# Moving the copy of the normalised sample rows from PSUM to SBUF onto another engine in the input-transpose phase

A Trainium2 kernel in raw Bass, reviewed for correctness before it was run.

## The reference

~~~python
import math
import jax
import jax.numpy as jnp
from jax import lax
import numpy as np
D_MODEL = 1024
BATCH = 1
SEQ = 512
DEPTH = 1
DEC_BATCH = 8
DEC_SEQ = 4
PAST_LEN = 2048
PAGE_SIZE = 128
N_HEADS = 8
HEAD_DIM = 64
D_ATTN = N_HEADS * HEAD_DIM
MOBA_BLOCK = 256
MOBA_TOPK = 3
Q_BLOCK = 128
N_GROUPS = 8
D_SGU = 512
GROUP_DIM = D_SGU // N_GROUPS
CHUNK = 128
N_BUCKETS = 32
MAX_DISTANCE = 128
EPS = 1e-6
LN_EPS = 1e-5
SPLIT_POINTS = (D_ATTN, 2 * D_ATTN, 3 * D_ATTN, 4 * D_ATTN, 4 * D_ATTN + D_SGU, 4 * D_ATTN + 2 * D_SGU, 4 * D_ATTN + 3 * D_SGU, 4 * D_ATTN + 3 * D_SGU + D_MODEL)
D_IN_PROJ = 4 * D_ATTN + 3 * D_SGU + 2 * D_MODEL
kernel_name = 'hybrid_moba_gmlp_decode_step'
def rmsnorm(x, g):
    xf = x.astype(jnp.float32)
    y = xf * lax.rsqrt(jnp.mean(xf * xf, axis=-1, keepdims=True) + EPS)
    return (y * g.astype(jnp.float32)).astype(x.dtype)
def layernorm(x, g, b):
    xf = x.astype(jnp.float32)
    mu = jnp.mean(xf, axis=-1, keepdims=True)
    var = jnp.mean(jnp.square(xf - mu), axis=-1, keepdims=True)
    y = (xf - mu) * lax.rsqrt(var + LN_EPS)
    return (y * g.astype(jnp.float32) + b.astype(jnp.float32)).astype(x.dtype)
def rel_bucket(dist):
    max_exact = N_BUCKETS // 2
    d = jnp.maximum(dist, 0)
    df = jnp.maximum(d, 1).astype(jnp.float32)
    log_b = max_exact + (jnp.log(df / max_exact) / math.log(MAX_DISTANCE / max_exact) * (N_BUCKETS - max_exact)).astype(jnp.int32)
    return jnp.where(d < max_exact, d, jnp.minimum(log_b, N_BUCKETS - 1))
def mixer_inputs(x, norm_g, w_in, ln_g, ln_b):
    b, s = x.shape[0], x.shape[1]
    h = rmsnorm(x, norm_g)
    proj = jnp.einsum('bsd,de->bse', h, w_in)
    q, k, v, g_a, u, v_s, g_b, m_a, m_b = jnp.split(proj, SPLIT_POINTS, axis=-1)
    q = q.reshape(b, s, N_HEADS, HEAD_DIM)
    k = k.reshape(b, s, N_HEADS, HEAD_DIM)
    v = v.reshape(b, s, N_HEADS, HEAD_DIM)
    u = jax.nn.gelu(u)
    v_s = layernorm(jax.nn.gelu(v_s), ln_g, ln_b)
    return q, k, v, g_a, u, v_s, g_b, m_a, m_b
def merge_branches(x, attn, sgu, g_a, g_b, m_a, m_b, w_pa, w_pb, w_o):
    b, s = x.shape[0], x.shape[1]
    y_a = attn.reshape(b, s, D_ATTN) * jax.nn.silu(g_a)
    y_b = sgu * jax.nn.silu(g_b)
    mixed = jax.nn.sigmoid(m_a) * jnp.einsum('bse,ed->bsd', y_a, w_pa) + jax.nn.sigmoid(m_b) * jnp.einsum('bse,ed->bsd', y_b, w_pb)
    return x + jnp.einsum('bsd,de->bse', mixed, w_o)
def moba_prompt(q, k, v, rel_table):
    b, s = q.shape[0], q.shape[1]
    n_blk = -(-s // MOBA_BLOCK)
    n_qb = s // Q_BLOCK
    pad = n_blk * MOBA_BLOCK - s
    kb = jnp.pad(k, ((0, 0), (0, pad), (0, 0), (0, 0))).reshape(b, n_blk, MOBA_BLOCK, N_HEADS, HEAD_DIM).transpose(0, 3, 1, 2, 4)
    vb = jnp.pad(v, ((0, 0), (0, pad), (0, 0), (0, 0))).reshape(b, n_blk, MOBA_BLOCK, N_HEADS, HEAD_DIM).transpose(0, 3, 1, 2, 4)
    k_mean = jnp.mean(kb.astype(jnp.float32), axis=3)
    q_pos = jnp.arange(s)
    q_blk = q_pos // MOBA_BLOCK
    gate = jnp.einsum('bshd,bhnd->bhsn', q.astype(jnp.float32), k_mean)
    gate = jnp.where(jnp.arange(n_blk)[None, :] < q_blk[:, None], gate, -jnp.inf)
    n_sel = min(MOBA_TOPK, n_blk)
    _, sel = lax.top_k(gate, n_sel)
    valid = sel < q_blk[None, None, :, None]
    def to_items(a):
        return a.reshape(b, N_HEADS, n_qb, Q_BLOCK, n_sel).transpose(0, 2, 1, 3, 4).reshape(b * n_qb, N_HEADS, Q_BLOCK, n_sel)
    q_items = q.reshape(b * n_qb, Q_BLOCK, N_HEADS, HEAD_DIM)
    b_idx = jnp.repeat(jnp.arange(b), n_qb)
    qb_idx = jnp.tile(jnp.arange(n_qb), b)
    table_t = rel_table.T.astype(jnp.float32)
    offs = jnp.arange(MOBA_BLOCK)
    h_ar = jnp.arange(N_HEADS)[:, None, None]
    scale = HEAD_DIM ** -0.5
    n_k_sel = n_sel * MOBA_BLOCK
    def step(args):
        q_i, sel_i, valid_i, bi, qbi = args
        kb_i = kb[bi]
        vb_i = vb[bi]
        pos_i = qbi * Q_BLOCK + jnp.arange(Q_BLOCK)
        own = (qbi * Q_BLOCK) // MOBA_BLOCK
        k_sel = kb_i[h_ar, sel_i].astype(jnp.float32)
        v_sel = vb_i[h_ar, sel_i].astype(jnp.float32)
        k_own = lax.dynamic_index_in_dim(kb_i, own, axis=1, keepdims=False).astype(jnp.float32)
        v_own = lax.dynamic_index_in_dim(vb_i, own, axis=1, keepdims=False).astype(jnp.float32)
        qf = q_i.astype(jnp.float32) * scale
        sel_pos = sel_i[..., None] * MOBA_BLOCK + offs
        own_pos = own * MOBA_BLOCK + offs
        s_sel = jnp.einsum('qhd,hqnkd->hqnk', qf, k_sel) + table_t[h_ar[..., None], rel_bucket(pos_i[None, :, None, None] - sel_pos)]
        s_sel = jnp.where(valid_i[..., None], s_sel, -jnp.inf).reshape(N_HEADS, Q_BLOCK, n_k_sel)
        s_own = jnp.einsum('qhd,hkd->hqk', qf, k_own) + table_t[:, rel_bucket(pos_i[:, None] - own_pos[None, :])]
        s_own = jnp.where(own_pos[None, None, :] <= pos_i[None, :, None], s_own, -jnp.inf)
        p = jax.nn.softmax(jnp.concatenate([s_sel, s_own], axis=-1), axis=-1)
        out = jnp.einsum('hqk,hqkd->qhd', p[..., :n_k_sel], v_sel.reshape(N_HEADS, Q_BLOCK, n_k_sel, HEAD_DIM)) + jnp.einsum('hqk,hkd->qhd', p[..., n_k_sel:], v_own)
        return out.astype(q.dtype)
    out = lax.map(step, (q_items, to_items(sel), to_items(valid), b_idx, qb_idx))
    return out.reshape(b, s, N_HEADS, HEAD_DIM)
def moba_sample(q, k, v, cache_k, cache_v, layer, page_table, rel_table):
    db, t = q.shape[0], q.shape[1]
    n_pages = page_table.shape[1]
    past = n_pages * PAGE_SIZE
    ppb = MOBA_BLOCK // PAGE_SIZE
    own = past // MOBA_BLOCK
    n_full = own
    r = past - own * MOBA_BLOCK
    q_pos = past + jnp.arange(t)
    table_t = rel_table.T.astype(jnp.float32)
    scale = HEAD_DIM ** -0.5
    qf = q.astype(jnp.float32) * scale
    offs = jnp.arange(MOBA_BLOCK)
    logit_parts = []
    k_loc, v_loc = k, v
    if r > 0:
        own_pages = page_table[:, own * ppb:]
        k_loc = jnp.concatenate([cache_k[layer, own_pages].reshape(db, r, N_HEADS, HEAD_DIM).astype(k.dtype), k], axis=1)
        v_loc = jnp.concatenate([cache_v[layer, own_pages].reshape(db, r, N_HEADS, HEAD_DIM).astype(v.dtype), v], axis=1)
    loc_pos = own * MOBA_BLOCK + jnp.arange(r + t)
    s_loc = jnp.einsum('bthd,bkhd->bhtk', qf, k_loc.astype(jnp.float32)) + table_t[:, rel_bucket(q_pos[:, None] - loc_pos[None, :])][None]
    s_loc = jnp.where(loc_pos[None, None, None, :] <= q_pos[None, None, :, None], s_loc, -jnp.inf)
    if n_full > 0:
        k_full = cache_k[layer, page_table[:, :n_full * ppb]]
        k_mean = jnp.mean(k_full.astype(jnp.float32).reshape(db, n_full, ppb * PAGE_SIZE, N_HEADS, HEAD_DIM), axis=2)
        gate = jnp.einsum('bthd,bnhd->bhtn', q.astype(jnp.float32), k_mean)
        n_sel = min(MOBA_TOPK, n_full)
        _, sel = lax.top_k(gate, n_sel)
        page_idx = sel[..., None] * ppb + jnp.arange(ppb)
        phys = page_table[jnp.arange(db)[:, None, None, None, None], page_idx]
        h6 = jnp.arange(N_HEADS)[None, :, None, None, None, None]
        rows = jnp.arange(PAGE_SIZE)
        n_k_sel = n_sel * MOBA_BLOCK
        k_sel = cache_k[layer, phys[..., None], rows, h6].reshape(db, N_HEADS, t, n_k_sel, HEAD_DIM).astype(jnp.float32)
        v_sel = cache_v[layer, phys[..., None], rows, h6].reshape(db, N_HEADS, t, n_k_sel, HEAD_DIM).astype(jnp.float32)
        sel_pos = (sel[..., None] * MOBA_BLOCK + offs).reshape(db, N_HEADS, t, n_k_sel)
        h4 = jnp.arange(N_HEADS)[None, :, None, None]
        s_sel = jnp.einsum('bthd,bhtkd->bhtk', qf, k_sel) + table_t[h4, rel_bucket(q_pos[None, None, :, None] - sel_pos)]
        p = jax.nn.softmax(jnp.concatenate([s_sel, s_loc], axis=-1), axis=-1)
        out = jnp.einsum('bhtk,bhtkd->bthd', p[..., :n_k_sel], v_sel) + jnp.einsum('bhtk,bkhd->bthd', p[..., n_k_sel:], v_loc.astype(jnp.float32))
    else:
        p = jax.nn.softmax(s_loc, axis=-1)
        out = jnp.einsum('bhtk,bkhd->bthd', p, v_loc.astype(jnp.float32))
    return out.astype(q.dtype)
def sgu_prompt(u, v_n, w_s, b_s):
    b, s = u.shape[0], u.shape[1]
    nc = s // CHUNK
    vg = v_n.reshape(b, nc, CHUNK, N_GROUPS, GROUP_DIM)
    w = jnp.tril(w_s)
    z = jnp.einsum('gts,bcsgd->bctgd', w, vg) + b_s.T[None, None, :, :, None]
    return u * z.reshape(b, s, D_SGU)
def sgu_sample(u, v_n, w_s, b_s):
    b, t = u.shape[0], u.shape[1]
    vg = v_n.reshape(b, t, N_GROUPS, GROUP_DIM)
    w = jnp.tril(w_s[:, :t, :t])
    z = jnp.einsum('gts,bsgd->btgd', w, vg) + b_s[:, :t].T[None, :, :, None]
    return u * z.reshape(b, t, D_SGU)
def setup_inputs(seed: int = 0) -> dict:
    key = jax.random.key(seed)
    ks = jax.random.split(key, 18)
    n_pages = PAST_LEN // PAGE_SIZE
    n_used = DEC_BATCH * n_pages
    n_phys = (5 * n_used) // 4
    nrm = jax.random.normal
    f32 = jnp.float32
    x_prompt = nrm(ks[0], (BATCH, SEQ, D_MODEL), f32)
    x_sample = nrm(ks[1], (DEC_BATCH, DEC_SEQ, D_MODEL), f32)
    cache_k = nrm(ks[2], (DEPTH, n_phys, PAGE_SIZE, N_HEADS, HEAD_DIM), f32)
    cache_v = nrm(ks[3], (DEPTH, n_phys, PAGE_SIZE, N_HEADS, HEAD_DIM), f32)
    page_table = jax.random.permutation(ks[4], n_phys)[:n_used].reshape(DEC_BATCH, n_pages).astype(jnp.int32)
    rel_bias = 0.5 * nrm(ks[5], (N_BUCKETS, N_HEADS), f32)
    norm_g = 1.0 + 0.1 * nrm(ks[6], (DEPTH, D_MODEL), f32)
    w_in = nrm(ks[7], (DEPTH, D_MODEL, D_IN_PROJ), f32) * D_MODEL ** -0.5
    sgu_ln_g = 1.0 + 0.1 * nrm(ks[8], (DEPTH, D_SGU), f32)
    sgu_ln_b = 0.02 * nrm(ks[9], (DEPTH, D_SGU), f32)
    w_s = nrm(ks[10], (DEPTH, N_GROUPS, CHUNK, CHUNK), f32) * CHUNK ** -0.5
    b_s = 1.0 + 0.1 * nrm(ks[11], (DEPTH, N_GROUPS, CHUNK), f32)
    w_pa = nrm(ks[12], (DEPTH, D_ATTN, D_MODEL), f32) * D_ATTN ** -0.5
    w_pb = nrm(ks[13], (DEPTH, D_SGU, D_MODEL), f32) * D_SGU ** -0.5
    w_o = nrm(ks[14], (DEPTH, D_MODEL, D_MODEL), f32) * D_MODEL ** -0.5
    final_norm_g = 1.0 + 0.1 * nrm(ks[15], (D_MODEL,), f32)
    return {'x_prompt': x_prompt, 'x_sample': x_sample, 'cache_k': cache_k, 'cache_v': cache_v,
            'page_table': page_table, 'rel_bias': rel_bias, 'norm_g': norm_g, 'w_in': w_in,
            'sgu_ln_g': sgu_ln_g, 'sgu_ln_b': sgu_ln_b, 'w_s': w_s, 'b_s': b_s,
            'w_pa': w_pa, 'w_pb': w_pb, 'w_o': w_o, 'final_norm_g': final_norm_g}
def reference(x_prompt, x_sample, cache_k, cache_v, page_table, rel_bias, norm_g, w_in, sgu_ln_g, sgu_ln_b, w_s, b_s, w_pa, w_pb, w_o, final_norm_g):
    xp, xs = x_prompt, x_sample
    k_p_rows, v_p_rows, k_s_rows, v_s_rows, sgu_rows = [], [], [], [], []
    for l in range(DEPTH):
        q, k, v, g_a, u, v_n, g_b, m_a, m_b = mixer_inputs(xp, norm_g[l], w_in[l], sgu_ln_g[l], sgu_ln_b[l])
        attn = moba_prompt(q, k, v, rel_bias)
        sgu = sgu_prompt(u, v_n, w_s[l], b_s[l])
        xp = merge_branches(xp, attn, sgu, g_a, g_b, m_a, m_b, w_pa[l], w_pb[l], w_o[l])
        k_p_rows.append(k)
        v_p_rows.append(v)
        q, k, v, g_a, u, v_n, g_b, m_a, m_b = mixer_inputs(xs, norm_g[l], w_in[l], sgu_ln_g[l], sgu_ln_b[l])
        attn = moba_sample(q, k, v, cache_k, cache_v, l, page_table, rel_bias)
        sgu = sgu_sample(u, v_n, w_s[l], b_s[l])
        xs = merge_branches(xs, attn, sgu, g_a, g_b, m_a, m_b, w_pa[l], w_pb[l], w_o[l])
        k_s_rows.append(k)
        v_s_rows.append(v)
        sgu_rows.append(v_n)
    y_prompt = rmsnorm(xp, final_norm_g)
    y_sample = rmsnorm(xs, final_norm_g)
    k_prompt_new = jnp.stack(k_p_rows)
    v_prompt_new = jnp.stack(v_p_rows)
    k_sample_new = jnp.stack(k_s_rows)
    v_sample_new = jnp.stack(v_s_rows)
    sgu_v_sample_new = jnp.stack(sgu_rows)
    return (y_prompt, y_sample, k_prompt_new, v_prompt_new, k_sample_new, v_sample_new, sgu_v_sample_new)
_drawn_inputs = setup_inputs
def setup_inputs(seed=0):
    import zlib
    import numpy as np
    out = dict(_drawn_inputs(seed))
    spreads = {}
    factors = {'cache_k': 3.185, 'cache_v': 2.94, 'sgu_ln_b': 2.893, 'b_s': 2.74}
    for name, (base, spread) in spreads.items():
        noise = np.random.default_rng([zlib.crc32(name.encode()), seed]).standard_normal(out[name].shape)
        drawn = base * np.exp(spread * noise) if base else spread * noise
        out[name] = jnp.asarray(drawn.astype(out[name].dtype))
    for name, factor in factors.items():
        out[name] = (out[name] * factor).astype(out[name].dtype)
    return out
~~~

## The kernel before

This version failed with a data race:

~~~text
PsumBankConflict: PSUM bank conflict (core 0): DVE READ(BK6) and the earlier Activation READ(BK6) both use PSUM bank 6, partitions 0-31, and nothing orders them: the earlier instruction is Activation instruction #19 and engine DVE is only synchronized with Activation instructions through #17. Two engines may not access one 2048-byte PSUM bank within the same 32-partition quadrant at the same time, reads included and whether or not their bytes overlap (here partitions 0-127 on Activation and 0-127 on DVE): the bank is one single-ported RAM per partition and the hardware does not arbitrate. On trn2 the NEFF runs to completion and NRT reports TRAINIUM_NC_ERROR_TYPE_PSUM_COLLISION (NRT_EXEC_COMPLETED_WITH_ERR, code 1004), a colliding read can return corrupted data and a colliding Activation or DVE write is mostly dropped; measured for every pairing of a PE write, an Activation read or write and a DVE read or write in one block, clean across quadrants and across banks. Order the two with a semaphore wait, or put them on different banks. (neuron-cc's scheduler fences such pairs, in a pass concourse does not run; Tile serializes the accesses to each PSUM bank.)
Prior Instruction I-8191 : ACT Activation out=[dt.float32@XS_110_set:[[256, 128], [1, 128]]] in=[dt.float32@BK6_set:[[512, 128], [1, 128]], 0, 1, 0] func=ActivationFunctionType.Copy  update:S[xs_ok]++1
[cut]
~~~

Parts that the change does not touch are left out, as marked.

~~~python
import math
from contextlib import ExitStack
import numpy as np
import concourse.bass as bass
from concourse import mybir
F32 = mybir.dt.float32
F32R = mybir.dt.float32r
I32 = mybir.dt.int32
ALU = mybir.AluOpType
ACT = mybir.ActivationFunctionType
AX = mybir.AxisListType
P = 128
DM = 1024
SEQ = 512
NB = 8
TD = 4
NSR = NB * TD
ROWS = SEQ + NSR
HALF = ROWS // 2
KC = DM // P
NH = 8
HD = 64
DA = NH * HD
PAIRS = DA // P
PAST = 2048
PG = 128
NPG = PAST // PG
PAGES = NB * NPG
TOPK = 3
NBUCK = 32
MAXD = 128
EPS = 1e-6
LN_EPS = 1e-5
UNIT = 8.0
NEG = -1e30
GELU_C = math.sqrt(2.0 / math.pi)
GELU_S = math.sqrt(0.044715)
VLEN = 384
KR = 5
VR_ = 4
KB = 6
N_QKV = 12
T_V = 8
T_GA, T_GMA, T_GV, T_GU, T_GB, T_GMB, T_PB, T_PA, T_WO = 12, 16, 24, 28, 32, 36, 44, 48, 52
COLUMN = (list(range(0, 12)) + list(range(12, 16)) + list(range(28, 36)) + list(range(20, 24))
          + list(range(16, 20)) + list(range(24, 28)) + list(range(36, 44)))
N_TILES = 60
GA, GB, GMA, GU, GV, GMB = 0, 4, 8, 16, 20, 16
PIECES = [(2 * i, 2 * i + 1) for i in range(6)] + [(12,), (13,), (14,), (15,)]
MIXED = [0, 2, 1, 3, 4, 6, 5, 7]
LAG = 20
CLOSE = {28: 132, 29: 133, 30: 134, 31: 137}
EXTRA = 116
STEPS = 144
# ... lines 55 to 66 left out
C_ID, C_SUM, C_OWN, C_PAIR, C_TRI = 0, 128, 256, 260, 262
C_COLS = 326
I_E15, I_ELOC, I_EVEC, I_VMASK, I_LOCM = 0, 512, 640, 1024, 1408
I_COLS = 1664
T_TRIL, T_REP, T_DIAG = 0, 128, 160
T_COLS = 192
# ... lines 73 to 111 left out
def build(nc, x_p, x_s, cache_k, cache_v, page_table, rel_bias, norm_g, w_in, ln_g, ln_b, w_s, b_s, w_pa, w_pb,
          w_o, fin_g, cst, ini, sgc, y_p, y_s, k_p, v_p, k_s, v_s, sgu_s):
    with ExitStack() as ctx:
# ... lines 115 to 122 left out
        def sem(name):
            return ctx.enter_context(nc.semaphore(name))
        x_at = top[0]
        XH = sb("XH", [P, KC, ROWS], F32R)
        XL = sb("XL", [P, KC, ROWS], F32R)
        wraw_at = top[0]
        WRAW = sb("WRAW", [P, 2, KC, 2 * P])
        wh_at = top[0]
        WH = sb("WH", [P, 2, KC, P], F32R)
        wl_at = top[0]
        WL = sb("WL", [P, 2, KC, P], F32R)
        kv_at = top[0]
        KRAW = sb("KRAW", [P, KR, DA])
        KT = sb("KT", [P, KB, PAIRS, P])
        v_at = top[0]
        VRAW = sb("VRAW", [P, VR_, DA])
        qk_at = top[0]
        QT = sb("QT", [P, PAIRS, ROWS])
        KTS = sb("KTS", [P, PAIRS, ROWS])
        VROW = sb("VROW", [P, 4, DA])
        TPH = sb("TPH", [P, NH, 2 * P])
        APX = sb("APX", [P, 2, SEQ])
        APT = sb("APT", [P, 2, SEQ])
        g_at = top[0]
        G = sb("G", [P, 24, ROWS])
        TG = sb("TG", [P, 2, ROWS])
        CST = sb("CST", [P, C_COLS])
        PTB = sb("PTB", [1, PAGES], I32)
        QC = sb("QC", [P, NB, PAIRS, 32])
        LOCS = sb("LOCS", [32, NB, 32])
        B15 = at("B15", [P, P], F32, top[0] - 4 * NB * 32)[96:128, :]
        VS = sb("VS", [P, DA])
        SC = sb("SC", [P, 4 * P])
        PT = sb("PT", [P, 4, P])
        SCL = sb("SCL", [32, 32])
        PLT = sb("PLT", [P, 32])
        OTS = sb("OTS", [P, P])
        ATS = sb("ATS", [P, PAIRS, NSR])
        KP = sb("KP", [P, 2, 4])
        R = sb("R", [P, 24])
        GS = sb("GS", [P, 24])
        CM1 = sb("CM1", [P, 8, 8])
        CM2 = sb("CM2", [P, 8, 8])
        RANK = sb("RANK", [P, 8])
        SEL = sb("SEL", [P, 8])
        BMX = sb("BMX", [P, 16])
        M1 = sb("M1", [P, 1])
        NEGM = sb("NEGM", [P, 1])
        OWN = sb("OWN", [P, 4, 2])
        OWS = sb("OWS", [P, 4])
        EB = sb("EB", [P, 4])
        L2 = sb("L2", [P, 5])
        LT = sb("LT", [P, 1])
        RL = sb("RL", [P, 1])
        LMX0 = sb("LMX0", [P, NB])
        LMX = sb("LMX", [P, NB])
        SS = sb("SS", [P, 16])
        MS = sb("MS", [P, 16])
        RSTD = sb("RSTD", [P, 8])
        NHALF = sb("NHALF", [P, 1])
        NMX = sb("NMX", [P, 2])
        PLS = sb("PLS", [P, 2])
        assert top[0] <= nc.sbuf_usable_end, (top[0], nc.sbuf_usable_end)
        o = g_at
        XR = at("XR", [P, 5, DM], F32, o); o += 5 * DM * 4
        GBC = at("GBC", [P, DM], F32, o); o += DM * 4
        JUNK = at("JUNK", [P, DM], F32, o); o += DM * 4
        INI = at("INI", [NBUCK, I_COLS], F32, o); o += I_COLS * 4
        TAB = at("TAB", [NBUCK, NH], F32, o); o += NH * 4
        TB = at("TB", [NBUCK, TD, P], F32, o); o += TD * P * 4
        VEC = at("VEC", [NH, VLEN], F32, o); o += VLEN * 4
        GROW = at("GROW", [1, DM], F32, o); o += DM * 4
        ONE = at("ONE", [1, P], F32, o); o += P * 4
        XS = at("XS", [P, KC, NSR], F32, o); o += KC * NSR * 4
        PSV = at("PSV", [P, DA], F32, o); o += DA * 4
        assert o <= g_at + 24 * ROWS * 4
        RS = at("RS", [P, 4, 4, P], F32, g_at + GB * ROWS * 4)
        RSS = at("RSS", [NSR, 4, P], F32, g_at + (GMA + 2) * ROWS * 4)
        WV = at("WV", [P, 2, 4, DA], F32, wraw_at)
        VH = at("VH", [P, 2, 2, DA], F32R, wh_at)
        VL = at("VL", [P, 2, 2, DA], F32R, wl_at)
        o = qk_at
        YBH = at("YBH", [P, PAIRS, ROWS], F32R, o); o += PAIRS * ROWS * 4
        YBL = at("YBL", [P, PAIRS, ROWS], F32R, o); o += PAIRS * ROWS * 4
        mh_at = o
        VEX = at("VEX", [P, 8, DA], F32, o)
        VN = at("VN", [P, 4, DA], F32, o); o += 4 * DA * 4
        VNS = at("VNS", [NSR, DA], F32, o); o += DA * 4
        WSR = at("WSR", [P, NH, P], F32, o); o += NH * P * 4
        TZ = at("TZ", [P, 2, PAIRS, P], F32, o - NH * P * 4)
        WST = at("WST", [P, NH, P], F32, o); o += NH * P * 4
        WSB = at("WSB", [NSR, NH, NSR], F32, o); o += NH * NSR * 4
        LNG = at("LNG", [P, DA], F32, mh_at - PAIRS * ROWS * 4)
        LNB = at("LNB", [P, DA], F32, mh_at - PAIRS * ROWS * 4 + DA * 4)
        BSB = at("BSB", [P, PAIRS, P], F32, o)
        SGC = at("SGC", [P, T_COLS], F32, o); o += PAIRS * P * 4
        BST = at("BST", [P, 2, 8], F32, o); o += 64
        assert o <= g_at, (o, g_at)
        MH = at("MH", [P, KC, ROWS], F32R, mh_at)
        ML = at("ML", [P, KC, ROWS], F32R, kv_at)
        assert kv_at + 4 * KC * ROWS <= v_at
        FX = [at(f"FX{r}", [P, DM], F32, (x_at + 8704 + 4096 * r) if r < 2 else (x_at + 17408 + 8704 + 4096 * (r - 2)) if r < 4 else v_at)
              for r in range(5)]
        FG = at("FG", [P, DM], F32, v_at + 4096)
        FJ = at("FJ", [P, DM], F32, g_at + GB * ROWS * 4)
        FT = 16
        BK = [ctx.enter_context(nc.psum_tensor(f"BK{i}", [P, 512], F32)) for i in range(8)]
        SCB, OUT = BK[4], BK[5]
        MB = [BK[0], BK[1], BK[6], BK[7]]
        TX = [BK[i] for i in (4, 5, 6, 7, 3, 1, 4, 5, 6, 7)]
        EARLY = [[BK[0], BK[1]], [BK[2], BK[3]]]
        VB = [BK[0], BK[2], BK[3], BK[1]]
        IDN = CST[:, C_ID:C_ID + P]
        SUM = CST[:, C_SUM:C_SUM + P]
        TRI = CST[:, C_TRI:C_TRI + 64].rearrange("p (n m) -> p n m", n=8)
        vec_d = nc.dram_tensor("vec_scratch", [NH, VLEN], F32, kind="Internal").ap()
# ... lines 239 to 250 left out
        rows_pe, rs_ev, rs_st, qc_ok = sem("rows_pe"), sem("rs_ev"), sem("rs_st"), sem("qc_ok")
        xs_ok, v_pe, v_act, v_dve, vp_pe, vp_ok, vs_pe, vs_ok = (sem(n) for n in ("xs_ok", "v_pe", "v_act", "v_dve", "vp_pe", "vp_ok", "vs_pe", "vs_ok"))
        loc_pe, loc_ok, lmx_pe, lmx_ok = sem("loc_pe"), sem("loc_ok"), sem("lmx_pe"), sem("lmx_ok")
        kt_pe, kt_act, kt_dve, sc_pe = sem("kt_pe"), sem("kt_act"), sem("kt_dve"), sem("sc_pe")
# ... lines 255 to 393 left out
        def _(pe):
# ... lines 395 to 445 left out
            def turn_x(u):
                r, kk = u // 2, u % 2
                n = P if r < 4 else NSR
                wait(pe, xn_ok, r + 1)
                if u >= 6:
                    pe.wait_ge(xt_lo, u - 5)
                for j in range(4):
                    k = 4 * kk + j
                    last = pe.transpose(TX[u][:, j * n:(j + 1) * n], XR[0:n, r, k * P:(k + 1) * P], IDN[0:n, 0:n])
                last.then_inc(xt_pe, 1)
            def rows(n):
# ... lines 457 to 495 left out
            for n in range(2, T_V):
# ... lines 497 to 507 left out
                run(half(n, 1))
            def v_step(n, kk, rr):
                k = 2 * (n - T_V) + kk
                for w, x in ((VH, XH), (VH, XL), (VL, XH)):
                    for r in rr:
                        last = mm(VB[r][:], x[:, k, r * P:(r + 1) * P], w[:, n % 2, kk, :], start=(k == 0 and w is VH and x is XH),
                                  stop=(k == KC - 1 and w is VL))
                return last
            def v_samples(kh):
                for j in range(4):
                    last = mm(BK[6][32 * j:32 * j + 32, :], XS[:, 4 * kh + j, :], WV[:, kh, j, :], start=(kh == 0), stop=(kh == 1))
                last.then_inc(vp_pe, 1)
            pe.wait_ge(tab_ok, 1)
            for n in range(T_V, N_QKV):
                pe.wait_ge(w_lo, n + 1)
                if n == N_QKV - 1:
                    for r in range(4):
                        for kk in range(2):
                            last = v_step(n, kk, (r,))
                        if r < 3:
                            last.then_inc(v_pe, 1)
                    last.then_inc(pj, 2)
                    break
                for kk in range(2):
                    if n == T_V and kk == 0:
                        pe.wait_ge(pj_ev[0], T_V)
                        pe.wait_ge(pj_ev[1], T_V)
                    v_step(n, kk, range(4)).then_inc(pj, 1)
                if n == T_V:
                    rows(T_V - 1)
# ... lines 538 to 543 left out
                if n == T_V + 1:
                    pe.wait_ge(rs_ev, 4)
                    pe.wait_ge(xs_ok, 2)
                    v_samples(0)
                if n == T_V + 2:
# ... lines 549 to 711 left out
                run(fill, 2)
                if t == 0:
                    pe.wait_ge(vp_ok, 1)
                    mm(BK[7][0:NSR, :], CST[:, C_SUM:C_SUM + NSR], PSV[:], start=True, stop=True).then_inc(vs_pe, 1)
                if t % 4 == 0 and 4 <= t <= PAGES:
                    page_scores(t // 4 - 1)
                for q in range(NPG * NB // 4):
                    if t == values_step(q):
                        for v in range(4 * q, 4 * q + 4):
                            page_values(v)
                if t % 16 == 3 and t > 16 and t < 144:
                    turn_probs(t // 16 - 1, t)
                if t % 16 == 4 and t > 16 and t < 144:
                    turn_local(t // 16 - 1, t)
                if t % 16 == 5 and t > 32:
                    turn_out(t // 16 - 2, t)
                if t == 139:
                    turn_out(NB - 1, t)
                if t % 4 == 0 and 20 <= t < 84:
                    prompt_turn(t // 4 - 5)
                if t % 4 == 1 and 21 <= t < 85:
                    prompt_values(t // 4 - 5)
                if t % 4 == 2 and 18 <= t < 82:
                    prompt_scores(t // 4 - 4)
                if t == 87:
                    turn_mixing()
                if t == 89:
                    sample_mixing()
                if t in (90, 92, 94, 96, 98):
                    turn_gated((t - 90) // 2)
                if t in (100, 102, 104, 106, 108):
                    spatial((t - 100) // 2)
                run(fill, 2)
            run(fill, 999)
            def out_rows(u):
                kk, r = u // 5, u % 5
                n = P if r < 4 else NSR
                wait(pe, h_ok, u - 3)
                for j in range(4):
                    last = pe.transpose(BK[4 + u % 4][0:n, j * P:(j + 1) * P], G[:, FT + 4 * kk + j, r * P:r * P + n], IDN)
                last.then_inc(fr_pe, 1)
            pe.wait_ge(mb_ev[0], 8)
            pe.wait_ge(mb_ev[1], 8)
            for n in range(T_WO, N_TILES):
                run(half(n, 0, MH, ML))
                second = half(n, 1, MH, ML)
                if n == T_WO + 4:
                    pe.wait_ge(pj_ev[0], evictions_before(n))
                    pe.wait_ge(pj_ev[1], evictions_before(n))
                    for u in range(5):
                        out_rows(u)
                if n == N_TILES - 1:
                    run(second, 4)
                    pe.wait_ge(pj_ev[0], evictions_before(N_TILES))
                    out_rows(5)
                    out_rows(6)
                run(second)
            pe.wait_ge(pj_ev[1], evictions_before(N_TILES))
            for u in range(7, 10):
                out_rows(u)
        @block.scalar
        def _(act):
            def copy(o, i):
                return act.activation(o, i, ACT.Copy)
            def split_hi(n):
                m = n // 2
                if n == 0:
                    act.wait_ge(w0_ld, 16)
                else:
                    act.wait_ge(w_ld[m % 2], w_need(m))
                wait(act, pj, 3 if n == 2 else matmuls_before(n - 1) if n > 1 else 0)
                if T_V <= n < N_QKV:
                    copy(VH[:, n % 2], WV[:, m % 2, n % 2 * 2:n % 2 * 2 + 2, :]).then_inc(w_hi, 1)
                    return
                copy(WH[:, n % 2], WRAW[:, m % 2, :, n % 2 * P:(n % 2 + 1) * P]).then_inc(w_hi, 1)
            def squares(r):
                n = P if r < 4 else NSR
                act.wait_ge(x_ld[r], 16)
                wait(act, ss_ok, r)
                act.activation(JUNK[0:n], XR[0:n, r, :], ACT.Square, accum_out=SS[0:n, r:r + 1]).then_inc(ss_ok, 1)
            def x_hi(r):
                n = P if r < 4 else NSR
                for kk in range(2):
                    u = 2 * r + kk
                    act.wait_ge(xt_pe, u + 1)
                    copy(XH[:, 4 * kk:4 * kk + 4, r * P:r * P + n], TX[u][:, 0:4 * n].rearrange("p (k n) -> p k n", k=4)).then_inc(xt_hi, 1)
            squares(0)
            act.wait_ge(gbc_pe, 1)
            copy(GBC[:, 512:DM], BK[3][:]).then_inc(gbc_ok, 1)
            squares(1)
            squares(2)
            x_hi(0)
            split_hi(0)
            x_hi(1)
            x_hi(2)
            split_hi(1)
            squares(3)
            squares(4)
            x_hi(3)
            x_hi(4)
            for kk in range(2):
                copy(XS[:, 4 * kk:4 * kk + 4, :], TX[8 + kk][:, 0:4 * NSR].rearrange("p (k n) -> p k n", k=4)).then_inc(xs_ok, 1)
            for h in range(2):
                for n in range(2):
                    act.wait_ge(pj, 2 * h + n + 1)
                    copy(QT[:, n, h * HALF:(h + 1) * HALF], EARLY[n][h][:, 0:HALF]).then_inc(pj_ev[h], 1)
                    if h == 1:
                        split_hi(n + 2)
            for n in range(2, T_V):
                for h in range(2):
                    act.wait_ge(pj, 2 * n + h + 1)
                    cols = slice(h * HALF, (h + 1) * HALF)
                    dst = QT[:, n, cols] if n < 4 else KTS[:, n - 4, cols]
                    copy(dst, BK[h][:, 0:HALF]).then_inc(pj_ev[h], 1)
                split_hi(n + 2)
            for n in range(T_V + 2, N_QKV + 1):
                split_hi(n)
            act.wait_ge(vp_pe, 2)
            copy(PSV[:], BK[6][:]).then_inc(vp_ok, 1)
            act.wait_ge(v_pe, 1)
            copy(VROW[:, 0, :], VB[0][:]).then_inc(pj_ev[0], N_QKV - T_V)
            act.wait_ge(v_pe, 3)
            copy(VROW[:, 2, :], VB[2][:]).then_inc(v_act, 1)
            split_hi(N_QKV + 1)
            def page_out(i):
                act.wait_ge(kt_pe, i + 1)
                wait(act, sc_pe, (i - KB) // 4 + 1)
                copy(KT[:, i % KB], BK[2][:].rearrange("p (c n) -> p c n", c=PAIRS)).then_inc(kt_act, 1)
            def evict(n, h):
                act.wait_ge(pj, 2 * n + h + 1)
                cols = slice(h * HALF, (h + 1) * HALF)
                src = BK[h][:, 0:HALF]
                if T_GA <= n < T_GMA or T_GB <= n < T_GMB:
                    if T_GB <= n < T_GB + 2 and h == 0:
                        act.wait_ge(ge_dve, 14 + 2 * (n - T_GB))
                    act.activation(TG[:, n % 2, cols], src, ACT.Tanh, scale=0.5).then_inc(tg_ok, 1)
                elif n < T_GV:
                    if n == T_GMA and h == 0:
                        act.wait_ge(rs_st, 16 * 10)
                        act.wait_ge(rs_ev, 4)
                    act.activation(G[:, GMA + n - T_GMA, cols], src, ACT.Tanh, scale=0.5).then_inc(pj_ev[h], 1)
                elif n < T_GU:
                    copy(G[:, GV + n - T_GV, cols], src).then_inc(pj_ev[h], 1)
                elif n < T_GB:
                    copy(G[:, GU + n - T_GU, cols], src).then_inc(pj_ev[h], 1)
                else:
                    j = n - T_GMB
                    if j < 4:
                        act.wait_ge(ug_ok, j + 1)
                    else:
                        act.wait_ge(vr_pe, 5)
                    act.activation(G[:, GMB + j, cols], src, ACT.Tanh, scale=0.5).then_inc(pj_ev[h], 1)
            def gelu_square(g):
                n = T_GV + g
                src = G[:, (GV if g < 4 else GU) + g % 4]
                act.wait_ge(pj_ev[0], n + 1)
                act.wait_ge(pj_ev[1], n + 1)
                wait(act, ge_dve, 2 * g - 2)
                act.activation(TG[:, g % 2], src, ACT.Square, scale=GELU_S).then_inc(ge_act, 1)
            def gelu_tanh(g):
                act.wait_ge(ge_dve, 2 * g + 1)
                act.activation(TG[:, g % 2], TG[:, g % 2], ACT.Tanh, scale=GELU_C).then_inc(ge_act, 1)
            def exponentials(b):
                act.wait_ge(eb_ok, b + 1)
                wait(act, lm_pe, b)
                wait(act, pt_pe, b)
                for x in range(4):
                    act.activation(SC[:, x * P:(x + 1) * P], SCB[:, x * P:(x + 1) * P], ACT.Exp, bias=EB[:, x:x + 1], scale=1.0 / UNIT,
                                   accum_out=L2[:, x:x + 1]).then_inc(ex_ok, 1)
                act.activation(SCL[:], LOCS[:, b, :], ACT.Exp, bias=NEGM[0:32, :], scale=1.0 / UNIT, accum_out=L2[0:32, 4:5]).then_inc(ex_ok, 1)
            def probs_out(b):
                act.wait_ge(pt_pe, b + 1)
                copy(PT[:], BK[2][:].rearrange("p (x n) -> p x n", x=4)).then_inc(pt_ev, 1)
            def prompt_exp(i):
                n = (i % 4 + 1) * P
                act.wait_ge(pm_ok, i + 1)
                wait(act, at_pe, i)
                for e in range(2):
                    act.activation(APX[:, e, 0:n], BK[6 + e][:, 0:n], ACT.Exp, bias=NMX[:, e:e + 1], scale=1.0 / UNIT,
                                   accum_out=PLS[:, e:e + 1]).then_inc(ae_ok, 1)
            def prompt_out(i):
                n = (i % 4 + 1) * P
                act.wait_ge(at_pe, i + 1)
                wait(act, av_pe, i)
                copy(APT[:, 0, 0:n], BK[6][:, 0:n]).then_inc(a0_ok, 1)
            def mix_high(m):
                n, x, h = unit_of(PIECES[m][0])
                j = mix_column(mix_tile(n), x)
                cols = slice(h * HALF, (h + len(PIECES[m])) * HALF)
                act.wait_ge(mix_ok, m + 1)
                if m == 0:
                    act.wait_ge(pv_pe, PAGES)
                copy(MH[:, j, cols], G[:, GMA + j, cols]).then_inc(mx_hi, 1)
            for t in range(STEPS):
                n = N_QKV + t // 4
                if t % 16 == 4 and t > 16 and t < 144:
                    probs_out(t // 16 - 1)
                if t % 4 == 0 and 4 <= t <= 128:
                    evict(n - 1, 1)
                    split_hi(n + 1)
                if t % 4 == 2 and t < 128:
                    evict(n, 0)
# ... lines 914 to 918 left out
                    gelu_square((t - 53) // 4)
                if t % 16 == 2 and t > 16 and t < 144:
                    exponentials(t // 16 - 1)
                if t % 4 == 3 and 19 <= t < 83:
                    prompt_exp(t // 4 - 4)
                if t % 4 == 3 and 55 <= t < 87:
                    gelu_tanh((t - 55) // 4)
                if t % 4 == 0 and 20 <= t < 84:
                    prompt_out(t // 4 - 5)
                if t == 111:
                    act.wait_ge(yb_ok, 5)
                    copy(YBH[:], G[:, GB:GB + 4, :]).then_inc(ybh_ok, 1)
                if 133 <= t < 133 + PAIRS:
                    c = t - 133
                    act.wait_ge(av_ev, 16)
                    act.wait_ge(pj, matmuls_before(T_PB))
                    copy(XH[:, c, 0:SEQ], G[:, GA + c, 0:SEQ]).then_inc(yah_ok, 1)
                if t == 141:
                    act.wait_ge(ya_ok, 1)
                    copy(XH[:, 0:4, SEQ:ROWS], G[:, GA:GA + 4, SEQ:ROWS]).then_inc(yah_ok, 1)
            for n in range(T_PA, T_WO):
                split_hi(n + 1)
                if n > T_PA:
                    mix_high(2 * (n - T_PA) - 1)
                mix_high(2 * (n - T_PA))
            for m in range(7, 10):
                mix_high(m)
            def squares_of(r, kk, done):
                n = P if r < 4 else NSR
                act.wait_ge(h_ok, 5 * kk + r + 1)
                wait(act, done, r)
                half = slice(512 * kk, 512 * kk + 512)
                act.activation(FJ[0:n, half], FX[r][0:n, half], ACT.Square, accum_out=SS[0:n, 8 * kk + r:8 * kk + r + 1]).then_inc(done, 1)
            for n in range(T_WO, N_TILES):
                if n + 1 < N_TILES:
                    split_hi(n + 1)
                for h in range(2):
                    if n == N_TILES - 1 and h == 1:
                        squares_of(0, 1, fss_ok)
                    act.wait_ge(pj, matmuls_before(n) + h + 1)
                    copy(G[:, FT + n - T_WO, h * HALF:(h + 1) * HALF], BK[h][:, 0:HALF]).then_inc(pj_ev[h], 1)
                    if n > T_WO + 4 and (n - T_WO - 5) * 2 + h < 5:
                        squares_of((n - T_WO - 5) * 2 + h, 0, fsa_ok)
            for r in range(1, 5):
                squares_of(r, 1, fss_ok)
        @block.vector
        def _(dve):
            chain = [0]
            def link(ins):
                ins.then_inc(dchain, 1)
                chain[0] += 1
                dve.wait_ge(dchain, chain[0])
            def f32(t):
                return t.bitcast(F32)
            def split_lo(n):
                dve.wait_ge(w_hi, n + 1)
                dve.tensor_tensor(WL[:, n % 2], WRAW[:, n // 2 % 2, :, n % 2 * P:(n % 2 + 1) * P], f32(WH[:, n % 2]), ALU.subtract).then_inc(w_lo, 1)
            dve.memset(ONE[:], 1.0).then_inc(zero_ok, 1)
            dve.memset(VS[:], 0.0).then_inc(zero_ok, 1)
            dve.memset(NHALF[:], -0.5).then_inc(zero_ok, 1)
            dve.memset(TB[:], 0.0).then_inc(zero_ok, 1)
            dve.memset(QC[:], 0.0).then_inc(zero_ok, 1)
            dve.memset(PLT[:], 0.0).then_inc(zero_ok, 1)
            dve.memset(L2[:], 0.0).then_inc(zero_ok, 1)
            dve.memset(LMX0[:], 0.0).then_inc(zero_ok, 1)
            dve.wait_ge(zero_ok, 8)
            dve.wait_ge(gbc_pe, 1)
            dve.tensor_copy(GBC[:, 0:512], BK[2][:]).then_inc(gbc_ok, 1)
            def mean_square(r):
                n = P if r < 4 else NSR
                dve.wait_ge(ss_ok, r + 1)
                dve.tensor_scalar(MS[0:n, r:r + 1], SS[0:n, r:r + 1], 1.0 / DM, EPS, ALU.mult, ALU.add).then_inc(ms_ok, 1)
            def normalise(r):
                n = P if r < 4 else NSR
                if r == 0:
                    dve.wait_ge(gbc_ok, 2)
                dve.wait_ge(rstd_ok, r + 1)
                dve.scalar_tensor_tensor(out=XR[0:n, r, :], in0=XR[0:n, r, :], scalar=RSTD[0:n, r:r + 1], in1=GBC[0:n], op0=ALU.mult,
                                         op1=ALU.mult).then_inc(xn_ok, 1)
            def x_lo(r):
                n = P if r < 4 else NSR
                for kk in range(2):
                    u = 2 * r + kk
                    dve.wait_ge(xt_hi, u + 1)
                    dst = slice(r * P, r * P + n)
                    dve.tensor_tensor(XL[:, 4 * kk:4 * kk + 4, dst], TX[u][:, 0:4 * n].rearrange("p (k n) -> p k n", k=4),
                                      f32(XH[:, 4 * kk:4 * kk + 4, dst]), ALU.subtract).then_inc(xt_lo, 1)
            for r in range(3):
                mean_square(r)
                normalise(r)
            x_lo(0)
            x_lo(1)
            x_lo(2)
            dve.wait_ge(w_lo, 1)
            split_lo(1)
            for r in range(3, 5):
                mean_square(r)
                normalise(r)
            x_lo(3)
            x_lo(4)
            dve.wait_ge(ini_ld, 32)
            tab = TAB[:]
            for t in range(TD):
                last = dve.tensor_copy(TB[:, t, t:t + 125:4].rearrange("p (g h) -> p g h", g=4),
                                       bass.AP(tab.tensor, tab.offset, [list(tab.ap[0]), [0, 4], [1, NH]]))
            last.then_inc(tb_ok, 1)
            def rows_out(n):
                i = n - 4
                bp, bs = BK[4 + 2 * (i % 2)], BK[5 + 2 * (i % 2)]
                dve.wait_ge(rows_pe, i + 1)
                dve.tensor_copy(RS[:, n % 4], bp[:].rearrange("p (r n) -> p r n", r=4))
                dve.tensor_copy(RSS[:, n % 4], bs[0:NSR, 0:P]).then_inc(rs_ev, 1)
            for n in range(N_QKV):
                if n < 4:
                    dve.wait_ge(pj_ev[1], n + 1)
                    for e in range(2):
                        rr = slice(e * HD, (e + 1) * HD)
                        last = dve.tensor_copy(QC[rr, :, n, 8 * n + 4 * e:8 * n + 4 * e + 4], QT[rr, n, SEQ:ROWS].rearrange("p (b t) -> p b t", t=TD))
                    last.then_inc(qc_ok, 1)
                if 4 <= n - 1 < T_V:
                    rows_out(n - 1)
                if n == T_V + 1:
                    dve.wait_ge(loc_pe, 1)
                    dve.wait_ge(tab_ok, 1)
                    link(dve.tensor_tensor(LOCS[:], BK[4][0:32, 0:256].rearrange("p (b n) -> p b n", b=NB), LOCS[:], ALU.add))
                    dve.tensor_reduce(LMX0[0:32, :], LOCS[:], AX.X, ALU.max).then_inc(loc_ok, 1)
                if n == N_QKV - 1:
                    dve.wait_ge(lmx_pe, 1)
                    dve.tensor_copy(LMX[:], BK[5][:, 0:NB]).then_inc(lmx_ok, 1)
                    dve.wait_ge(v_pe, 2)
                    dve.tensor_copy(VROW[:, 1, :], VB[1][:]).then_inc(v_dve, 1)
                    dve.wait_ge(pj, matmuls_before(N_QKV))
                    dve.tensor_copy(VROW[:, 3, :], VB[3][:]).then_inc(pj_ev[1], N_QKV - T_V)
                split_lo(n + 2)
                if n == 1:
                    dve.wait_ge(tab_pe, 1)
                    dve.tensor_copy(B15, BK[2][96:128, 0:P])
                    src = BK[3][0:32, 0:32]
                    dve.tensor_tensor(LOCS[:], bass.AP(src.tensor, src.offset, [list(src.ap[0]), [0, NB], [1, 32]]),
                                      INI[:, I_LOCM:I_LOCM + 256].rearrange("p (b n) -> p b n", b=NB), ALU.add)
                    dve.tensor_tensor(VEC[:], BK[3][0:NH, 64:64 + VLEN], INI[0:NH, I_VMASK:I_VMASK + VLEN], ALU.add).then_inc(tab_ok, 1)
            def page_out(i):
                dve.wait_ge(kt_pe, i + 1)
                wait(dve, sc_pe, (i - KB) // 4 + 1)
                dve.tensor_copy(KT[:, i % KB], BK[3][:].rearrange("p (c n) -> p c n", c=PAIRS)).then_inc(kt_dve, 1)
            def silu(n, h):
                k = n - T_GA if n < T_GMA else 4 + n - T_GB
                if n == T_GB and h == 0:
                    dve.wait_ge(rs_st, 16 * 10)
                dve.wait_ge(tg_ok, 2 * k + h + 1)
                cols = slice(h * HALF, (h + 1) * HALF)
                g = (GA + n - T_GA) if n < T_GMA else (GB + n - T_GB)
                dve.scalar_tensor_tensor(out=G[:, g, cols], in0=TG[:, n % 2, cols], scalar=1.0, in1=BK[h][:, 0:HALF], op0=ALU.add,
                                         op1=ALU.mult).then_inc(pj_ev[h], 1)
            def gelu_inner(g):
                src = G[:, (GV if g < 4 else GU) + g % 4]
                dve.wait_ge(ge_act, 2 * g + 1)
                dve.scalar_tensor_tensor(out=TG[:, g % 2], in0=TG[:, g % 2], scalar=1.0, in1=src, op0=ALU.add, op1=ALU.mult).then_inc(ge_dve, 1)
            def gelu_outer(g):
                src = G[:, (GV if g < 4 else GU) + g % 4]
                dve.wait_ge(ge_act, 2 * g + 2)
                dve.scalar_tensor_tensor(out=src, in0=TG[:, g % 2], scalar=1.0, in1=src, op0=ALU.add, op1=ALU.mult).then_inc(ge_dve, 1)
            def gate_product(c):
                dve.wait_ge(pj_ev[0], T_GB + c + 1)
                dve.wait_ge(pj_ev[1], T_GB + c + 1)
                dve.wait_ge(ge_dve, 2 * (4 + c) + 2)
                dve.tensor_tensor(G[:, GB + c], G[:, GB + c], G[:, GU + c], ALU.mult).then_inc(ug_ok, 1)
            def page_sums(q):
                b, x = q // 4, q % 4
                dve.wait_ge(sc_pe, q + 1)
                if x == 0:
                    wait(dve, r_ok, b)
                sc = SCB[:, x * P:(x + 1) * P]
                summed = dve.tensor_reduce(KP[:, 0, x:x + 1], sc, AX.X, ALU.add)
                if x == 3:
                    link(summed)
                    last_page = SCB[96:128, 3 * P:4 * P]
                    link(dve.tensor_tensor(last_page, last_page, B15, ALU.add))
                peak = dve.tensor_reduce(KP[:, 1, x:x + 1], sc, AX.X, ALU.max)
                if x == 3:
                    link(peak)
                    gate_rows(b)
            def gate_rows(b):
                own, pair, kp = CST[:, C_OWN:C_OWN + 4], CST[:, C_PAIR:C_PAIR + 2], KP[:]
                dve.tensor_tensor(R[:, 0:8].rearrange("p (x j) -> p x j", x=4), bass.AP(pair.tensor, pair.offset, [list(pair.ap[0]), [0, 4], [1, 2]]),
                                  bass.AP(kp.tensor, kp.offset, [list(kp.ap[0]), [1, 4], [0, 2]]), ALU.mult)
                dve.tensor_tensor(R[:, 8:24].rearrange("p (x j) -> p x j", x=4), bass.AP(own.tensor, own.offset, [list(own.ap[0]), [0, 4], [1, 4]]),
                                  bass.AP(kp.tensor, kp.offset + 4, [list(kp.ap[0]), [1, 4], [0, 4]]), ALU.mult).then_inc(r_ok, 1)
            def choose(b):
                dve.wait_ge(gm_pe, b + 1)
                dve.tensor_copy(GS[:], BK[2][:, 0:24]).then_inc(gm_ev, 1)
                dve.wait_ge(gm_ev, b + 1)
                ga, sel, pair = GS[:, 0:8], SEL[:], CST[:, C_PAIR:C_PAIR + 2]
                by_m = bass.AP(ga.tensor, ga.offset, [list(ga.ap[0]), [0, 8], [1, 8]])
                by_n = bass.AP(ga.tensor, ga.offset, [list(ga.ap[0]), [1, 8], [0, 8]])
                dve.tensor_tensor(CM1[:], by_m, by_n, ALU.is_gt)
                link(dve.tensor_tensor(CM2[:], by_m, by_n, ALU.is_equal))
                link(dve.tensor_tensor(CM2[:], CM2[:], TRI, ALU.mult))
                link(dve.tensor_tensor(CM1[:], CM1[:], CM2[:], ALU.add))
                link(dve.tensor_reduce(RANK[:], CM1[:], AX.X, ALU.add))
                link(dve.tensor_scalar(SEL[:], RANK[:], TOPK - 0.5, NEG, ALU.is_ge, ALU.mult))
# ... lines 1120 to 1325 left out
            def residual(u):
                kk, r = u // 5, u % 5
                n = P if r < 4 else NSR
                dve.wait_ge(fr_pe, u + 1)
                if u == 0:
                    dve.wait_ge(fx_ld, 16 * 5)
                hx = FX[r][0:n, 512 * kk:512 * kk + 512]
                dve.scalar_tensor_tensor(out=hx, in0=BK[4 + u % 4][0:n, :], scalar=0.25, in1=hx, op0=ALU.mult, op1=ALU.add).then_inc(h_ok, 1)
            for n in range(T_WO, N_TILES):
# ... lines 1335 to 1404 left out
_INS = ["x_prompt", "x_sample", "cache_k", "cache_v", "page_table", "rel_bias", "norm_g", "w_in", "sgu_ln_g", "sgu_ln_b",
        "w_s", "b_s", "w_pa", "w_pb", "w_o", "final_norm_g"]
_OUTS = [(1, SEQ, DM), (NB, TD, DM), (1, 1, SEQ, NH, HD), (1, 1, SEQ, NH, HD), (1, NB, TD, NH, HD), (1, NB, TD, NH, HD), (1, NB, TD, DA)]
def kernel(**inputs):
# ... lines 1409 to 1414 left out
    for name, a in named:
        arrays[f"in_{name}"] = a
        args.append(nc.dram_tensor(f"in_{name}", a.shape, mybir.dt.from_np(a.dtype), kind="ExternalInput").ap())
    for i, shape in enumerate(_OUTS):
        args.append(nc.dram_tensor(f"out_{i}", shape, F32, kind="ExternalOutput").ap())
# ... lines 1420 to 1423 left out
~~~

## The change

The transposed, normalised sample rows are kept in full fp32 in `XS`, so that the sample V rows can be computed from unsplit operands in `v_samples`. The two copies out of `TX[8]` and `TX[9]` move from the scalar engine to the vector engine, right after `x_lo(4)`. That engine already reads those two banks last, so program order takes the place of the missing ordering between two engines reading one bank.

~~~diff
--- before.py
+++ after.py
@@ -808,10 +808,8 @@
             squares(3)
             squares(4)
             x_hi(3)
             x_hi(4)
-            for kk in range(2):
-                copy(XS[:, 4 * kk:4 * kk + 4, :], TX[8 + kk][:, 0:4 * NSR].rearrange("p (k n) -> p k n", k=4)).then_inc(xs_ok, 1)
             for h in range(2):
                 for n in range(2):
                     act.wait_ge(pj, 2 * h + n + 1)
                     copy(QT[:, n, h * HALF:(h + 1) * HALF], EARLY[n][h][:, 0:HALF]).then_inc(pj_ev[h], 1)
@@ -1015,8 +1013,10 @@
                 mean_square(r)
                 normalise(r)
             x_lo(3)
             x_lo(4)
+            for kk in range(2):
+                dve.tensor_copy(XS[:, 4 * kk:4 * kk + 4, :], TX[8 + kk][:, 0:4 * NSR].rearrange("p (k n) -> p k n", k=4)).then_inc(xs_ok, 1)
             dve.wait_ge(ini_ld, 32)
             tab = TAB[:]
             for t in range(TD):
                 last = dve.tensor_copy(TB[:, t, t:t + 125:4].rearrange("p (g h) -> p g h", g=4),
~~~

## The check

The check is the build for the chip, then a run in the instruction-level simulator with its race detector on. The run must end, and the outputs must be finite and agree with the reference within bounds. The ways it can end:

A. it passes
B. a data race: two accesses to the same memory (SBUF, PSUM or DRAM) that nothing orders, a PSUM bank conflict among them
C. a semaphore race: a wait that different increments can meet, or an increment or clear that is not ordered with a wait and can change what the wait sees
D. deadlock or hang: instructions wait on each other for ever, whether the build finds the cycle, the simulator stops, or the run times out
E. NaN or inf turns up in an output or on the way
F. wrong values: finite, but they differ from the reference by more than the check allows
G. a read of memory that was never written or still holds another tile's data, or an access out of bounds
H. the build refuses the kernel: no space, an operand or instruction that the hardware rules do not allow, or a check of the builder such as low-precision accumulation
I. the chip stops the program with an error

## The review, before the run

**Banks 6 and 7, the reported conflict.** `TX[8]` is `BK[6]` and `TX[9]` is `BK[7]`. The old scalar copies ran beside `x_lo(4)`, which reads the same banks on the vector engine. The Trainium skill (PSUM — Partial Sum Buffer) counts read against read in one bank and quadrant as a collision.

Now the scalar engine reads each of these banks once in this phase, in `x_hi(4)`. The vector engine waits `dve.wait_ge(xt_hi, u + 1)` with u = 8 and 9 before its reads in `x_lo(4)`. The new copies follow in program order, so they are behind both scalar reads and, through `xt_pe`, behind the transposes.

**Next writer of these banks.** `rows_out` puts i = 0 and 2 in banks 4/5 and i = 1 and 3 in banks 6/7, so `rows(5)` is the first reuse. It needs KTS tile 1, which is evicted in iteration n = 5.

By then the PE must have waited on `w_lo` for the tiles it multiplies. `split_lo(2)` and every later split come after the XS copies in vector program order, so a `w_lo` wait of 3 or more covers them. The old cover came through scalar evictions; the new one comes through `w_lo`. The body of `half` is not shown, but it cannot use `WL[n % 2]` without that wait.

**`xs_ok`.** Two increments, both now from the vector engine, meet one visible wait, `pe.wait_ge(xs_ok, 2)`. There is one producer, and the total equals the threshold.

**Deadlock.** The copies add no wait. They precede `dve.wait_ge(ini_ld, 32)` and only delay what follows them in vector program order, such as `tb_ok`. At n = 9 the PE also waits `rs_ev` 4. That comes from `rows_out(7)` in vector iteration 8, fed by `rows(T_V - 1)` in PE iteration 8. There is no cycle.

**XS memory.** Overlay offsets from `g_at`: XR 0, GBC 20480, JUNK 24576, INI 28672, TAB 35328, TB 35360, VEC 37408, GROW 38944, ONE 43040, XS 43552–44576, PSV to 46624, limit 52224. No initial buffer overlaps XS. G tile 20 covers it later, but its scalar write waits on a `pj` count far past `v_samples`.

**Code after the old stop.**
- `v_samples` writes four 32-partition quadrants of bank 6. It starts at `kh == 0` and stops at `kh == 1`, so the start flags do not clear one another. Between the two halves, the visible uses are banks 0–3 for V, 4 for LOCS and 5 for LMX.
- Weight indices agree: n = 8, 9 fill `WV` slot 0 with k = 0–3, and n = 10, 11 fill slot 1 with k = 4–7, matching `XS[:, 4 * kh + j, :]`.
- The scalar read for PSV waits `vp_pe` 2. The PE waits `vp_ok` before writing bank 7 at t = 0, and prompt scores reuse bank 6 only from t = 18.
- Bank 7 at t = 0 is free, since the PE has already waited `rs_ev` 4.

**Shapes and numerics.** The source is `[P, 4, 32]` fp32 PSUM and the destination is `[P, 4, 32]` fp32 SBUF, the same bytes as before. Both halves fill all eight K chunks of XS, so nothing is read unwritten.

**Least trust.** The earlier run stopped at this conflict, so the rest of the sample-V path has not been shown to run. The refill of `WRAW`, which `WV` shares, must wait for `v_samples`, and the reader of bank 7 that signals `vs_ok` is also out of view. The separate `vp_pe` increment for each half suggests that the refill is gated slot by slot. A second unordered access there is the main residual danger.

Chances: A 73%, B 11%, C 2%, D 5%, E 1%, F 4%, G 2%, H 1%, I 1%.

Forecast: A.

## The result

The version read memory that it had not written, or went out of bounds.

~~~text
RuntimeError: Attempt to read data for sbuf tensor WRAW_51 (id: 8) accessed memory that's potentially conflicting with
  - WV_114 (line 117, 
~~~

## The repair

A later version passed the same check. Against the failing version:

~~~diff
--- before.py
+++ after.py
@@ -964,18 +964,21 @@
             chain = [0]
             def link(ins):
                 ins.then_inc(dchain, 1)
                 chain[0] += 1
                 dve.wait_ge(dchain, chain[0])
             def f32(t):
                 return t.bitcast(F32)
             def split_lo(n):
                 dve.wait_ge(w_hi, n + 1)
+                if T_V <= n < N_QKV:
+                    dve.tensor_tensor(VL[:, n % 2], WV[:, n // 2 % 2, n % 2 * 2:n % 2 * 2 + 2, :], f32(VH[:, n % 2]), ALU.subtract).then_inc(w_lo, 1)
+                    return
                 dve.tensor_tensor(WL[:, n % 2], WRAW[:, n // 2 % 2, :, n % 2 * P:(n % 2 + 1) * P], f32(WH[:, n % 2]), ALU.subtract).then_inc(w_lo, 1)
             dve.memset(ONE[:], 1.0).then_inc(zero_ok, 1)
             dve.memset(VS[:], 0.0).then_inc(zero_ok, 1)
             dve.memset(NHALF[:], -0.5).then_inc(zero_ok, 1)
             dve.memset(TB[:], 0.0).then_inc(zero_ok, 1)
             dve.memset(QC[:], 0.0).then_inc(zero_ok, 1)
             dve.memset(PLT[:], 0.0).then_inc(zero_ok, 1)
             dve.memset(L2[:], 0.0).then_inc(zero_ok, 1)
             dve.memset(LMX0[:], 0.0).then_inc(zero_ok, 1)
~~~

## Why

**The fault.** `WRAW` and `WV` are two names for the same SBUF bytes: `WV = at("WV", [P, 2, 4, DA], F32, wraw_at)`. Tiles 0–7 and 12 onward use the first name. The four V tiles, `T_V` = 8 to `N_QKV` - 1 = 11, use the second.

The scalar engine knows this. `split_hi` has a branch, `if T_V <= n < N_QKV:`, that copies `WV[:, m % 2, n % 2 * 2:n % 2 * 2 + 2, :]` into `VH`. The vector engine's `split_lo` has no such branch. For every n it runs `dve.tensor_tensor(WL[:, n % 2], WRAW[:, n // 2 % 2, :, n % 2 * P:(n % 2 + 1) * P], f32(WH[:, n % 2]), ALU.subtract)`.

**How the message arises.** The vector loop calls `split_lo(n + 2)`, so trip n = 6 reaches `split_lo(8)`, the first V tile in its program order. It waits for `w_hi` 9, which `split_hi(8)` supplies after reading `WV` slot 0. It then reads slot 0 as `WRAW`, while those bytes hold `WV` data. That matches "Attempt to read data for sbuf tensor WRAW_51" conflicting with "WV_114".

**More than a name.** One slot is 2048 floats under either shape, but the layouts differ. For even n, `VH[:, 0]` holds slot floats 0–1023 in order. The `WRAW` slice takes 128 floats out of every 256: 0–127, 256–383, and so on to 1919. Only the first 128 of 1024 elements meet their own high part.

For odd n, `VH` holds floats 1024–2047 and the slice starts at 128. The two agree only in the last 128, at 1920–2047. So seven eighths of the result is the difference of two unrelated weights instead of a rounding remainder.

`v_step` then reads `VL`, an overlay on `WL` (`VL = at("VL", [P, 2, 2, DA], F32R, wl_at)`). No line shown writes `VL` under that name. A read of `VL` would probably have drawn a second refusal of the same kind (not run).

**The change under review** did not cause this. The lines of `split_lo` are older. The earlier run stopped at the PSUM bank conflict, and this run stops with a different message.

**The repair.** The added test `if T_V <= n < N_QKV:` and the subtraction beneath it are the whole cure. The subtraction reads `WV` with the same slot and row slice as `split_hi`, subtracts the matching `f32(VH[:, n % 2])`, and writes `VL`. Names, layouts and operands then agree, so the values are corrected and the check is not merely silenced.

The `return` keeps the old subtraction from running as well. Each tile still gives one `w_lo` increment after the same `w_hi` wait, so the PE's `pe.wait_ge(w_lo, n + 1)` counts as before.

The repair leaves the `XS` copies on the vector engine, and that version passes. So the moved copies cured the bank conflict without a new fault that this check can find.

**Not settled.** The message is cut and names no instruction or engine. Apart from `split_hi`, which branches, `split_lo` is the only reader of `WRAW` in the lines shown. Since the repair alters nothing else, a V-tile `split_lo` is the reader. That the first failing call is n = 8 rests on program order, not on the message.

## On a chip

It would do harm on a chip, by the code's own arithmetic: no overlay check would stop the program there, and `VL` would hold differences of mismatched weights in seven eighths of its elements. `VH` plus `VL` would then act as weights from wrong positions, so the prompt V rows in `VROW` would be finite but wrong; the sample rows, computed in `v_samples` from the unsplit `WV`, would escape this. This rests on the code; no chip run is shown.

## The review in hindsight

The review traced `v_samples` and wrote "Weight indices agree: n = 8, 9 fill `WV` slot 0 with k = 0–3". That was right for `WV` and `XS`, but the check stopped there. The split path of the same four tiles, from `WV` through `VH` and `VL` to `v_step`, was not followed.

`split_lo` entered only as an ordering event: "`split_lo(2)` and every later split come after the XS copies in vector program order". The review does not mention its operands. Both functions are printed. `split_hi` branches on `T_V <= n < N_QKV` and `split_lo` does not, although the loop calls it for tiles 8–11 through `split_lo(n + 2)`. A search for the writer of `VL`, which `v_step` reads, finds none in the lines shown.

The unwritten-read check closed too early: "Both halves fill all eight K chunks of XS, so nothing is read unwritten" covers only `XS`.

The review did see that code behind the old stop had not been shown to run, and it named the memory `WRAW` shares with `WV`. The risk it drew from that sharing was a missing wait on the refill, and it gave G 2%. Its ordering argument for the bank conflict, the `xs_ok` count and the moved copies holds: the repair keeps them and passes. One detail is off: `x_hi(1)` also reads banks 6 and 7, as `TX[2]` and `TX[3]`, but earlier in the same scalar program order.

## What to carry to other kernels

When a change clears a race that stopped the run, the code after the old stop still has to be checked like new code. Where one buffer has two names with different layouts, list every reader and writer on each engine, and check that all of them switch names on the same tile range. If one half of a paired step, such as a high and low split, has a branch for special tiles, look for the same branch in the other half and for a writer of every overlay that is read.
